# A change to a kernel

A Trainium2 kernel in Tile. Each change is traced through the code before it is run; then its result is given, and at the end why.

## The inputs

From the reference program:

~~~python
D_MODEL = 1024
BATCH = 1
SEQ = 1024
DEPTH = 1
DEC_BATCH = 8
DEC_SEQ = 1
PAST_LEN = 8192
PAGE_SIZE = 128
GDN_HEADS = 4
GDN_HEAD_DIM = 128
GDN_WIDTH = GDN_HEADS * GDN_HEAD_DIM
CONV_W = 4
GDN_CHUNK = 64
S5_WIDTH = D_MODEL - GDN_WIDTH
S5_GROUP = 16
S5_GROUPS = S5_WIDTH // S5_GROUP
S5_STATE = 64
MIX_WIDTH = GDN_WIDTH + S5_WIDTH
D_FF = 4 * D_MODEL
N_PROJ = 3 * GDN_WIDTH + GDN_WIDTH + 2 * GDN_HEADS + S5_WIDTH
DN_ALPHA = (2.0 * DEPTH) ** 0.25
DN_BETA = (8.0 * DEPTH) ** -0.25
NORM_EPS = 1e-6
kernel_name = "hymba_gdn_s5_deepnorm_step"
_first_inputs = setup_inputs
~~~

The reference program's inputs, by name, type and shape:

~~~text
x_prompt: float32 [1, 1024, 1024]
x_sample: float32 [8, 1, 1024]
state_gdn: float32 [1, 8, 4, 128, 128]
state_conv: float32 [1, 8, 3, 1536]
state_ssm_re: float32 [1, 8, 32, 64]
state_ssm_im: float32 [1, 8, 32, 64]
w_in: float32 [1, 1024, 2568]
w_conv: float32 [1, 4, 1536]
gdn_a_log: float32 [1, 4]
gdn_dt_bias: float32 [1, 4]
gdn_norm_w: float32 [1, 128]
s5_a_re: float32 [1, 32, 64]
s5_a_im: float32 [1, 32, 64]
s5_b_re: float32 [1, 32, 64, 16]
s5_b_im: float32 [1, 32, 64, 16]
s5_c_re: float32 [1, 32, 16, 64]
s5_c_im: float32 [1, 32, 16, 64]
s5_d: float32 [1, 512]
s5_log_dt: float32 [1, 32]
w_glu: float32 [1, 512, 512]
b_glu: float32 [1, 512]
w_out: float32 [1, 1024, 1024]
ln1_g: float32 [1, 1024]
ln1_b: float32 [1, 1024]
w_ff1: float32 [1, 1024, 4096]
w_ff2: float32 [1, 4096, 1024]
ln2_g: float32 [1, 1024]
ln2_b: float32 [1, 1024]
~~~

## The kernel

This version passes the check below. Parts that the changes do not touch are left out, as marked.

~~~python
import numpy as np
from contextlib import ExitStack
import concourse.bass as bass
import concourse.bacc as bacc
import concourse.tile as tile
from concourse import mybir
from concourse.bass_utils import run_bass_kernel_spmd
F32 = mybir.dt.float32
F32R = mybir.dt.float32r
AF = mybir.ActivationFunctionType
OP = mybir.AluOpType
PSUM = bass.MemoryType.PSUM
DRAM = bass.MemoryType.DRAM
NT = 1032
NP = 1024
BLK = [(0, 344), (344, 344), (688, 344)]
PBLK = [(0, 384), (384, 384), (768, 264)]
ALPHA = float(2.0 ** 0.25)
TWO_PI = 2.0 * np.pi
class Kernel:
    def __init__(self, ctx, tc, a):
        self.ctx, self.tc, self.nc, self.a = ctx, tc, tc.nc, a
        pool = lambda name, bufs, **k: ctx.enter_context(tc.tile_pool(name=name, bufs=bufs, **k))
        self.cp = pool("consts", 1)
        self.wp = pool("weights", 3)
        self.bp = pool("big", 16)
        self.dp = pool("scratch", 1, space=DRAM)
    def const(self, name, shape, src=None, dt=F32):
        t = self.cp.tile(shape, dt, name=name, tag=name)
        if src is not None:
            self.nc.sync.dma_start(t, self.a[src])
        return t
    def big(self, name, dt=F32, pool=None):
        return (pool or self.bp).tile([128, NT], dt, name=name, tag="big")
    def role(self, name, tag, bufs, dt=F32):
        return self.pa.tile([128, NT], dt, name=name, tag=tag, bufs=bufs)
    def cv(self, name, dt=F32):
        return self.role(name, "cv", 2, dt)
    def qk(self, name, dt=F32):
        return self.role(name, "qkv", 12, dt)
    def zt(self, name):
        return self.zp.tile([128, 384], F32, name=name, tag="zt")
    def psum(self, mm, sm, ch=0):
        if getattr(self, "ps_ctx", None):
            self.ps_ctx.close()
        self.ps_ctx = ExitStack()
        p = lambda name, n: self.ps_ctx.enter_context(
            self.tc.tile_pool(name=name, bufs=n, space=PSUM, reuse_waits="tile"))
        self.mm, self.sm = p("mm", mm), p("sm", sm)
        self.ch = p("ch", ch) if ch else None
    def psm(self, name="ps"):
        return self.sm.tile([128, 512], F32, name=name, tag="sm")
    def pch(self, name="pc"):
        return self.ch.tile([128, 512], F32, name=name, tag="ch")
    def tmp(self, name, n, dt=F32, bufs=2, p=128):
        return self.tp.tile([p, n], dt, name=name, tag=name, bufs=bufs)
    def split(self, src, hi, lo, scale=None, lo_eng=None):
        nc = self.nc
        if scale is None:
            nc.scalar.activation(hi, src, AF.Copy)
            (lo_eng or nc.vector).tensor_tensor(lo, src, hi.bitcast(F32), op=OP.subtract)
        else:
            nc.scalar.activation(hi, src, AF.Copy, scale=scale)
            nc.vector.scalar_tensor_tensor(lo, src, scale, hi.bitcast(F32), op0=OP.mult, op1=OP.subtract)
    def load_w(self, src, pool=None):
        nc = self.nc
        raw = self.wp.tile([128, 512], F32, name="wraw", tag="wraw", bufs=2)
        nc.sync.dma_start(raw, src)
        if pool is None:
            hi = self.wp.tile([128, 512], F32R, name="whi", tag="whi")
            lo = self.wp.tile([128, 512], F32R, name="wlo", tag="wlo")
        else:
            hi, lo = pool
        self.split(raw, hi, lo, lo_eng=self.wlo)
        r = lambda z: z.rearrange("p (k m) -> p k m", m=128)
        return r(hi), r(lo)
    def load_w8(self, src):
        return [self.load_w(src[:, 0:512]), self.load_w(src[:, 512:1024])]
    def dense(self, w, mov, c0, n, ps):
        self.dense_k([(w, mov, c0, n, ps)])
    def dense_k(self, units):
        nc = self.nc
        last = 4 * len(units[0][0]) - 1
        for k in range(last + 1):
            for w, mov, c0, n, ps in units:
                hi, lo = w[k // 4]
                mh, ml = mov[k]
                mh, ml = mh[:, c0:c0 + n], ml[:, c0:c0 + n]
                nc.tensor.matmul(ps, hi[:, k % 4, :], mh, start=(k == 0), stop=False)
                nc.tensor.matmul(ps, hi[:, k % 4, :], ml, start=False, stop=False)
                nc.tensor.matmul(ps, lo[:, k % 4, :], mh, start=False, stop=(k == last))
    def mmps(self, n):
        return self.mm.tile([128, 512], F32, name="mm", tag="mm")[:, :n]
    def load_x(self, k):
        raw = self.cv("xraw")
        self.nc.sync.dma_start(raw, self.a["xT"][k])
        hi, lo = self.big("xhi", F32R), self.big("xlo", F32R)
        self.split(raw, hi, lo)
        self.xs.append((hi, lo))
    def setup(self):
        nc = self.nc
        c = self.const
        wba = self.sp.tile([128, 64], F32, name="wba", tag="wba")
# ... lines 104 to 117 left out
        self.ones = c("ones", [128, 128])
        nc.vector.memset(self.ones, 1.0)
        self.onesd = c("onesd", [128, 128])
        nc.vector.memset(self.onesd, 1.0 / 1024)
        self.mhalf = c("mhalf", [128, 1])
        nc.vector.memset(self.mhalf, -0.5)
        self.phalf = c("phalf", [128, 8])
        nc.vector.memset(self.phalf, 0.5)
        self.sraw = c("sraw", [128, 12, 8])
        self.ncp = c("ncp", [128, 12, 3])
        self.w16h = c("w16h", [128, 8, 16], dt=F32R)
        w3 = wba.rearrange("p (k m) -> p k m", m=8)
        nc.scalar.activation(self.w16h[:, :, 0:8], w3, AF.Copy)
        nc.vector.tensor_tensor(self.w16h[:, :, 8:16], w3, self.w16h[:, :, 0:8].bitcast(F32), op=OP.subtract)
    def ba(self):
        nc = self.nc
        c = self.const
        ab = self.cv("ab")[:16]
        for c0, n in BLK:
            ps = self.mmps(n)[:16]
# ... lines 138 to 142 left out
        pp = self.psm()
        pt = pp[:, :64].rearrange("p (c v) -> p c v", v=8)
        for i in range(8):
            nc.tensor.matmul(pt[:, i, :], ab[:, 128 * i:128 * i + 128], self.e16, start=True, stop=True)
        nc.tensor.matmul(pp[:8, 64:72], ab[:, 1024:1032], self.e16, start=True, stop=True)
        bl = c("bl", [128, 36])
        al = c("al", [128, 36])
        nc.gpsimd.memset(bl[:, 32:36], 0.0)
        nc.gpsimd.memset(al[:, 32:36], 0.0)
        v = nc.vector
        v.tensor_copy(bl[:, :32].rearrange("p (h c) -> p h c", c=8), pt[:, :, 0:4].rearrange("p c h -> p h c"))
        v.tensor_copy(al[:, :32].rearrange("p (h c) -> p h c", c=8), pt[:, :, 4:8].rearrange("p c h -> p h c"))
        v.tensor_copy(bl[:8, 32:36], pp[:8, 64:68])
        v.tensor_copy(al[:8, 32:36], pp[:8, 68:72])
# ... lines 157 to 178 left out
        ps = self.psm()
# ... lines 180 to 198 left out
    def conv_tile(self, t):
        nc = self.nc
        w = self.load_w8(self.a["win"][t])
        raw = self.cv("craw")
        nc.gpsimd.memset(raw[:, 0:3], 0.0)
        for c0, n in BLK:
            ps = self.mmps(n)
            self.dense(w, self.xs, c0, n, ps)
            m = min(n, NP - c0)
            nc.scalar.activation(raw[:, 3 + c0:3 + c0 + m], ps[:, :m], AF.Copy)
            if m < n:
                nc.scalar.activation(self.sraw[:, t, :], ps[:, m:], AF.Copy)
        nc.gpsimd.tensor_scalar(self.ncp[:, t, :], raw[:, 1024:1027], 1.0, None, op0=OP.mult)
        out = self.qk("cx")[:, :NP]
        cw = self.wconv
        nc.scalar.activation(out, raw[:, 0:NP], AF.Copy, scale=cw[:, t, 0:1])
        for j in (1, 2, 3):
            nc.vector.scalar_tensor_tensor(out, raw[:, j:j + NP], cw[:, t, j:j + 1], out, op0=OP.mult, op1=OP.add)
        th = raw[:, 0:NP]
        nc.scalar.activation(th, out, AF.Tanh, scale=0.5)
        nc.scalar.activation(th, th, AF.Identity, bias=self.ones[:, 0:1])
        nc.gpsimd.tensor_tensor(out, th, out, op=OP.mult)
        return out
    def z_tile(self, h):
        nc = self.nc
        w = self.load_w8(self.a["win"][12 + h])
        z = self.big("mixo", pool=self.zpool)
        for c0, n in BLK:
            ps = self.mmps(n)
            self.dense(w, self.xs, c0, n, ps)
            th = self.zt("zt")[:, :n]
            nc.scalar.activation(th, ps, AF.Tanh, scale=0.5)
            nc.vector.scalar_tensor_tensor(z[:, c0:c0 + n], th, 1.0, ps, op0=OP.add, op1=OP.mult)
        return z
    def gdn_prep(self, h, q, k, v, pool):
        nc = self.nc
        V = nc.vector
        uq = []
        for half in range(2):
            p = self.psm()
            for i in range(4):
                c = 4 * half + i
                nc.tensor.transpose(p[:, 128 * i:128 * i + 128], q[:, 128 * c:128 * c + 128], self.ident)
            for i in range(4):
                hc = 8 * h + 4 * half + i
                nc.scalar.activation(self.tmp("junk", 128, bufs=1), p[:, 128 * i:128 * i + 128], AF.Square,
                                     accum_out=self.ssq[:, hc:hc + 1])
            ps = []
            for j in range(2):
                p = self.psm().rearrange("p (c w i) -> p c w i", w=2, i=128)
                ps.append(p)
                for i in range(2):
                    c = 4 * half + 2 * j + i
                    cs = slice(128 * c, 128 * c + 128)
                    nc.tensor.matmul(p[:, i, 0, :], k[:, cs], k[:, cs], start=True, stop=True)
                    nc.tensor.matmul(p[:, i, 1, :], k[:, cs], q[:, cs], start=True, stop=True)
                for i in range(2):
                    hc = 8 * h + 4 * half + 2 * j + i
                    V.scalar_tensor_tensor(self.tmp("junk", 128, bufs=1), p[:, i, 0, :], 1.0, self.ident,
                                           op0=OP.mult, op1=OP.mult, accum_out=self.ssk[:, hc:hc + 1])
            hs = slice(8 * h + 4 * half, 8 * h + 4 * half + 4)
# ... lines 260 to 270 left out
                hc = 8 * h + 4 * half + i
                nc.tensor.transpose(p[:, 128 * i:128 * i + 128], self.gc[:, hc:hc + 1].to_broadcast([128, 128]),
                                    self.ident)
            for i in range(4):
                hc = 8 * h + 4 * half + i
                V.scalar_tensor_tensor(dt[:, i, :], p[:, 128 * i:128 * i + 128], self.gc[:, hc:hc + 1],
                                       self.maskneg, op0=OP.subtract, op1=OP.min)
            nc.scalar.activation(dt, dt, AF.Exp)
            u = self.big("uq", pool=pool)[:, :NP].rearrange("p (c w i) -> p c w i", w=2, i=128)
            for cc in range(4):
                hc = 8 * h + 4 * half + cc
                V.scalar_tensor_tensor(u[:, cc], ps[cc // 2][:, cc % 2], self.s2[:, hc:hc + 1],
                                       dt[:, cc, None, :].to_broadcast([128, 2, 128]),
                                       op0=OP.mult, op1=OP.mult)
            uq.append(u)
        vn = v.rearrange("p (c d) -> p c d", d=128)
        vps = []
        for half in range(2):
            p = self.psm()
            vps.append(p)
            for i in range(4):
                c = 4 * half + i
                nc.tensor.transpose(p[:, 128 * i:128 * i + 128], v[:, 128 * c:128 * c + 128], self.ident)
        for half in range(2):
            for i in range(4):
                c = 4 * half + i
                nc.scalar.activation(vn[:, c, :], vps[half][:, 128 * i:128 * i + 128], AF.Copy,
                                     scale=self.n4[:, 8 * h + c:8 * h + c + 1])
        return vn, uq
    def gdn_invert(self, uqs):
        nc = self.nc
        V = nc.vector
        du = self.dp.tile([16, 4, 32, 32], F32, name="du", tag="du", bufs=2)
        dy = self.dp.tile([16, 4, 32, 32], F32, name="dy", tag="dy", bufs=2)
        for hi in range(2):
            for half in range(2):
                u = uqs[hi][half]
                r = (2 * hi + half) * 4
                for b in range(4):
                    s = slice(32 * b, 32 * b + 32)
                    nc.sync.dma_start(du[r:r + 4, b].rearrange("c j i -> j c i"), u[s, :, 0, s])
                nc.gpsimd.tensor_tensor(u[:, :, 0, :], u[:, :, 0, :],
                                        self.mask32[:, None, :].to_broadcast([128, 4, 128]), op=OP.mult)
        pu = self.cv("pu")[:64, :1024]
        nc.sync.dma_start(pu, du.rearrange("c b j i -> (c b) (j i)"))
        py = self.cv("py")[:64, :1024]
        nc.sync.dma_start(py, self.a["eye32"])
        u3 = pu.rearrange("p (j i) -> p j i", i=32)
        y3 = py.rearrange("p (j i) -> p j i", i=32)
        pt = self.gp.tile([64, 256], F32, name="pt", tag="pt", bufs=1)
        for i in range(31, 0, -1):
            sh = [64, i, 32 - i]
            t3 = pt[:, :i * (32 - i)].rearrange("p (j i) -> p j i", i=32 - i)
            V.tensor_tensor(t3, u3[:, 0:i, i:i + 1].to_broadcast(sh), y3[:, i:i + 1, i:].to_broadcast(sh),
                            op=OP.mult)
            V.tensor_tensor(y3[:, 0:i, i:], y3[:, 0:i, i:], t3, op=OP.subtract)
        nc.sync.dma_start(dy.rearrange("c b j i -> (c b) (j i)"), py)
        return dy
    def gdn_merge(self, uqs, dy):
        nc = self.nc
        V = nc.vector
        lo, up = slice(0, 64), slice(64, 128)
        R = range(2)
        b4 = lambda z: z.rearrange("p (c i) -> p c i", i=128)
        b64 = lambda z: z[:, :256].rearrange("p (c i) -> p c i", i=64)
        for hi in R:
            us = uqs[hi]
            y0 = self.y0
            x0, tt, x1, t64 = [], [], [], []
            for g in R:
                r = (2 * hi + g) * 4
                for b in range(4):
                    s = slice(32 * b, 32 * b + 32)
                    nc.sync.dma_start(y0[g][s, :, s], dy[r:r + 4, b].rearrange("c j i -> j c i"))
            for g in R:
                x0.append(b4(self.tmp("d2", 512)))
                for i in range(4):
                    V.transpose(x0[g][:, i, :], y0[g][:, i, :])
            ps = [b4(self.psm()) for g in R]
            for g in R:
                for i in range(4):
                    nc.tensor.matmul(ps[g][:, i, :], us[g][:, i, 0, :], x0[g][:, i, :], start=True, stop=True)
            for g in R:
                tt.append(b4(self.tmp("d2", 512)))
                nc.scalar.activation(tt[g], ps[g], AF.Copy)
            ps = [b4(self.psm()) for g in R]
            for g in R:
                for i in range(4):
                    nc.tensor.matmul(ps[g][:, i, :], tt[g][:, i, :], y0[g][:, i, :], start=True, stop=True)
            for g in R:
                for s in (lo, up):
                    V.tensor_tensor(us[g][s, :, 0, s], y0[g][s, :, s], ps[g][s, :, s], op=OP.subtract)
            ps = [b4(self.psm()) for g in R]
            for g in R:
                for i in range(4):
                    nc.tensor.transpose(ps[g][lo, i, lo], us[g][lo, i, 0, lo], self.ident[lo, lo])
            for g in R:
                x1.append(b64(self.tmp("x1", 256, p=64)))
                nc.scalar.activation(x1[g], ps[g][lo, :, lo], AF.Copy)
            ps = [b64(self.psm()) for g in R]
            for g in R:
                for i in range(4):
                    nc.tensor.matmul(ps[g][up, i, :], us[g][lo, i, 0, up], x1[g][:, i, :], start=True, stop=True)
            for g in R:
                t64.append(b64(self.tmp("t64", 256)))
                nc.scalar.activation(t64[g][up], ps[g][up], AF.Copy)
            ps = [b64(self.psm()) for g in R]
            for g in R:
                for i in range(4):
                    nc.tensor.matmul(ps[g][lo, i, :], t64[g][up, i, :], us[g][up, i, 0, up], start=True, stop=True)
            for g in R:
                nc.scalar.activation(us[g][lo, :, 0, up], ps[g][lo], AF.Copy, scale=-1.0)
    def gdn_chain(self, heads, qkv, pre, zs):
        nc = self.nc
        V = nc.vector
        S = {h: None for h in heads}
        late = None
        for c in range(8):
            cs = slice(128 * c, 128 * c + 128)
            col = {h: slice(8 * h + c, 8 * h + c + 1) for h in heads}
            u = {h: pre[h][1][c // 4][:, c % 4] for h in heads}
            kd, r, qs, w, o, ps = {}, {}, {}, {}, {}, {}
            p = self.pch()
            for i, h in enumerate(heads):
                nc.tensor.transpose(p[:, 128 * i:128 * i + 128], qkv[h][1][:, cs], self.ident)
            for i, h in enumerate(heads):
                kd[h] = self.tmp("kd", 128, bufs=3)
                nc.scalar.activation(kd[h], p[:, 128 * i:128 * i + 128], AF.Copy, scale=self.edec[:, col[h]])
            for h in heads:
                vn = pre[h][0][:, c, :]
                if c == 0:
                    r[h] = vn
                    continue
                p = self.pch()
                nc.tensor.matmul(p[:, 0:128], qkv[h][1][:, cs], S[h], start=True, stop=True)
                nc.tensor.matmul(p[:, 128:256], qkv[h][0][:, cs], S[h], start=True, stop=True)
                r[h] = self.tmp("gr", 128)
                V.scalar_tensor_tensor(r[h], p[:, 0:128], self.nege[:, col[h]], vn, op0=OP.mult, op1=OP.add)
                qs[h] = self.tmp("gqs", 128)
                nc.scalar.activation(qs[h], p[:, 128:256], AF.Copy, scale=self.egc[:, col[h]])
            for h in heads:
                p = self.pch()
                nc.tensor.matmul(p[:, 0:128], u[h][:, 0, :], r[h], start=True, stop=True)
                w[h] = self.tmp("gw", 128)
                V.tensor_copy(w[h], p[:, 0:128])
            for h in heads:
                ps[h] = p = self.pch()
                nc.tensor.matmul(p[:, 0:128], kd[h], w[h], start=True, stop=True)
                nc.tensor.matmul(p[:, 128:256], u[h][:, 1, :], w[h], start=True, stop=True)
            for h in heads:
                S2 = self.tmp("gS%d" % (h % 2), 128)
                if c:
                    V.scalar_tensor_tensor(S2, S[h], self.egl[:, col[h]], ps[h][:, 0:128], op0=OP.mult, op1=OP.add)
                else:
                    V.tensor_copy(S2, ps[h][:, 0:128])
                S[h] = S2
            for h in heads:
                o[h] = self.tmp("go", 128, bufs=4)
                if c:
                    V.tensor_tensor(o[h], ps[h][:, 128:256], qs[h], op=OP.add)
                else:
                    V.tensor_copy(o[h], ps[h][:, 128:256])
            if late:
                late()
            def late(c=c, cs=cs, col=col, o=o):
                p = self.pch()
                for i, h in enumerate(heads):
                    nc.tensor.transpose(p[:, 128 * i:128 * i + 128], o[h], self.ident)
                for i, h in enumerate(heads):
                    V.scalar_tensor_tensor(zs[h][:, cs], p[:, 128 * i:128 * i + 128], self.gnw, zs[h][:, cs],
                                           op0=OP.mult, op1=OP.mult)
            for h in heads:
                sso = self.tmp("sso", 1)
                nc.scalar.activation(self.tmp("junk", 128, bufs=1), o[h], AF.Square, accum_out=sso)
                nc.gpsimd.tensor_scalar(sso, sso, 1.0 / 128, self.cq[:, col[h]], op0=OP.mult, op1=OP.add)
                nc.gpsimd.tensor_tensor(sso, sso, self.mhalf[:, 0:1], op=OP.pow)
# ... lines 447 to 452 left out
    def gdn_sample(self, zs):
        nc = self.nc
        V = nc.vector
        arena = self.qk("arena")
        used = [0]
        def c(name, shape):
            n = int(np.prod(shape[1:]))
            z = arena[:shape[0], used[0]:used[0] + n]
            used[0] += n
            assert used[0] <= NT
            if len(shape) == 3:
                z = z.rearrange("p (a b) -> p a b", b=shape[2])
            if len(shape) == 4:
                z = z.rearrange("p (a b c) -> p a b c", b=shape[2], c=shape[3])
            return z
# ... lines 468 to 470 left out
        for j in range(4):
            src = hist[:, :, j, :] if j < 3 else self.sraw
            dst = y if j == 0 else t
            V.tensor_tensor(dst, src, cw[:, :, j:j + 1].to_broadcast([128, 12, 8]), op=OP.mult)
            if j:
# ... lines 476 to 493 left out
        nc.tensor.matmul(rn, self.ones[:64, :], rd, start=True, stop=True)
        qk = c("qk_s", [128, 32, 2])
        V.tensor_tensor(qk[:, :, 0], x2[:, 32:64], rn[:, 32:64], op=OP.mult)
        V.scalar_tensor_tensor(qk[:, :, 1], x2[:, 0:32], float(128 ** -0.5), rn[:, 0:32], op0=OP.mult, op1=OP.mult)
        dg = c("dg_s", [8, 2, 4, 8])
        egs = c("egs", [8, 4])
# ... lines 500 to 508 left out
        t32 = c("t32_s", [128, 32])
        V.tensor_tensor(t32, qk[:, :, 0], qk[:, :, 1], op=OP.mult)
        p2 = self.psm()
        nc.tensor.matmul(p2[:, 0:32], self.ones, t32, start=True, stop=True)
        s0 = []
        prow = self.qk("prow")[:, :NP].rearrange("p (a e) -> p a e", e=128)
        pb = [self.psm().rearrange("p (a e) -> p a e", e=128) for _ in range(2)]
        for p in pb:
            V.memset(p, 0.0)
        for h in range(4):
            s = self.big("s0")[:, :NP].rearrange("p (b e) -> p b e", e=128)
            nc.sync.dma_start(s, self.a["sgdn"][h])
            s0.append(s)
            for b in range(8):
                r = 32 * (b % 4)
                nc.tensor.matmul(pb[h // 2][r:r + 2, 2 * (h % 2) + b // 4, :], qk[:, 8 * h + b, :], s[:, b, :],
                                 start=True, stop=True)
        for i in range(2):
# ... lines 527 to 561 left out
        rows = self.zp.tile([96, 384], F32R, name="rows", tag="zt")[:, :256]
# ... lines 563 to 579 left out
    def s5_params(self):
        nc = self.nc
        V, G = nc.vector, nc.gpsimd
        sp = self.sp
        C = lambda name, shape, src=None: self._s5c(name, shape, src)
        are, aim, ldt = C("are", [128, 32], "are"), C("aim", [128, 32], "aim"), C("ldt", [128, 32], "ldt")
        self.h0 = C("h0", [128, 32, 8], "h0")
# ... lines 587 to 598 left out
        V.tensor_tensor(er, are, dt, op=OP.mult)
# ... lines 600 to 602 left out
        MAGIC = 12582912.0
# ... lines 604 to 617 left out
        def renorm(a, b):
            V.tensor_tensor(t1, a, a, op=OP.mult)
            V.tensor_tensor(t2, b, b, op=OP.mult)
            V.tensor_tensor(t1, t1, t2, op=OP.add)
            V.tensor_scalar(m, t1, -0.5, 1.5, op0=OP.mult, op1=OP.add)
            V.tensor_tensor(a, a, m, op=OP.mult)
            V.tensor_tensor(b, b, m, op=OP.mult)
        def cmul(o, a, b, w1, w2, nb=None):
            (orr, oi), (ar, ai), (br, bi) = o, a, b
            V.tensor_tensor(w1, ar, br, op=OP.mult)
            V.tensor_tensor(w2, ai, bi, op=OP.mult)
            V.tensor_tensor(orr, w1, w2, op=OP.subtract)
            V.tensor_tensor(w1, ar, bi, op=OP.mult)
            V.tensor_tensor(w2, ai, br, op=OP.mult)
            V.tensor_tensor(oi, w1, w2, op=OP.add)
# ... lines 633 to 639 left out
        w1, w2 = (sp.tile([128, 32, 16], F32, name="w5", tag="t5", bufs=3) for _ in range(2))
# ... lines 641 to 649 left out
        V.tensor_tensor(t1, are, are, op=OP.mult)
# ... lines 651 to 686 left out
    def _s5c(self, name, shape, src=None):
        t = self.sp.tile(shape, F32, name=name, tag=name, bufs=1)
        if src is not None:
            self.nc.sync.dma_start(t, self.a[src])
        return t
    def stmp(self, name, n):
        return self.sp.tile([128, n], F32, name=name, tag=name, bufs=2)
    def u_tiles(self, ts):
        units, out = [], []
        for t in ts:
            w = self.load_w8(self.a["win"][16 + t])
            for b, (c0, n) in enumerate(BLK):
                units.append((w, self.xs, c0, n, (self.mmps(n) if t == ts[0] else self.psm()[:, :n])))
        return units
    def u_evac(self, ts, units):
        nc = self.nc
        dus = []
        for i, t in enumerate(ts):
# ... lines 705 to 713 left out
            du = self.dp.tile([128, NT], F32, name="us", tag="us", bufs=4)
# ... lines 715 to 717 left out
    def u_tile(self, t):
        units = self.u_tiles([t])
        for u in units:
            self.dense_k([u])
        return self.u_evac([t], units)[0]
    def s5_part(self, t, du):
        nc = self.nc
        V, G = nc.vector, nc.gpsimd
# ... lines 726 to 729 left out
        sb = lambda name, shape, bufs=1: sp.tile(shape, F32, name=name, tag=name, bufs=bufs)
        U = sb("U", [128, 4, 144], 2)
# ... lines 732 to 739 left out
        def load(name, src, sg=None):
            z = sb(name, [128, 4, 16], 2)
            nc.sync.dma_start(z, self.a[src][:, gs, :])
            if sg is not None:
                G.tensor_scalar(z, z, sg, None, op0=OP.mult)
            return z
# ... lines 746 to 758 left out
        sh = [128, 4, 8, 16]
        lr = lambda a, b: self.lpr[:, gs, a:b, None].to_broadcast([128, 4, b - a, 16])
        li = lambda a, b: self.lpi[:, gs, a:b, None].to_broadcast([128, 4, b - a, 16])
        bc = lambda z, k: z[:, :, None, :].to_broadcast([128, 4, k, 16])
        t5 = lambda: sb("t5", [128, 4, 8, 16], 3)
        nat, tm = t5(), t5()
        V.tensor_tensor(nat, lr(0, 8), bc(Bb, 8), op=OP.mult)
# ... lines 766 to 787 left out
        MT = sb("MT", [128, 4, 128], 2)
        G.memset(MT, 0.0)
        kt = sp.tile([16, 4, 128], F32, name="kt", tag="t5", bufs=3)
# ... lines 791 to 796 left out
        for s in range(8):
            nc.sync.dma_start(MT[16 * (7 - s):16 * (7 - s) + 16, :, 16 * s:128], kt[:, :, 0:128 - 16 * s])
        cs, sn = sb("cs", sh), sb("sn", sh)
        hi = lambda i: self.phi[i][:, gs, :, None].to_broadcast(sh)
        lo = lambda i: self.plo[i][:, gs, None, :].to_broadcast(sh)
        tm = t5()
        V.tensor_tensor(cs, hi(0), lo(0), op=OP.mult)
        G.tensor_tensor(tm, hi(1), lo(1), op=OP.mult)
        V.tensor_tensor(cs, cs, tm, op=OP.subtract)
        tm = t5()
        V.tensor_tensor(sn, hi(0), lo(1), op=OP.mult)
        G.tensor_tensor(tm, hi(1), lo(0), op=OP.mult)
# ... lines 809 to 822 left out
        for j in range(2):
# ... lines 824 to 838 left out
            nc.scalar.activation(self.glast[:, g0 + 2 * j:g0 + 2 * j + 2], b2[:, :, 127], AF.Copy)
            nc.scalar.activation(Hc[:, :, 128:136], self.h0[:, g0 + 2 * j:g0 + 2 * j + 2, :], AF.Copy)
            y = self.psm()[:, :272].rearrange("p (g m) -> p g m", m=136)
            for i in range(2):
# ... lines 843 to 850 left out
        for s in range(8):
            nc.sync.dma_start(yv[s], ge[16 * s:16 * s + 16, :, 0:128])
        nc.sync.dma_start(self.ysd[t // 2][rows, NP:NT].rearrange("(g c) b -> c g b", c=16), ge[0:16, :, 128:136])
    def s5_states(self):
        nc = self.nc
        V = nc.vector
        C = lambda name, shape: self._s5c(name, shape)
        ps = self.psm()
# ... lines 859 to 863 left out
        w = self.sp.tile([128, 32, 8], F32, name="ssmw", tag="t5", bufs=3)
        ih0 = self.sp.tile([128, 32, 8], F32, name="ih0", tag="t5", bufs=3)
        nc.sync.dma_start(ih0, self.a["h0s"])
        V.tensor_scalar(ih0, ih0, self.sgn, None, op0=OP.mult)
        V.tensor_tensor(w, self.lpr[:, :, 1:2].to_broadcast([128, 32, 8]), self.h0, op=OP.mult)
        V.tensor_tensor(self.hinS, self.hinS, w, op=OP.add)
        V.tensor_tensor(w, self.lpi[:, :, 1:2].to_broadcast([128, 32, 8]), ih0, op=OP.mult)
        V.tensor_tensor(self.hinS, self.hinS, w, op=OP.add)
        nc.sync.dma_start(self.a["ssm_s"], self.hinS)
    def glu(self):
        nc = self.nc
        V = nc.vector
        ys = []
        raws = []
        for t in range(4):
            raw = self.big("ysr")
            nc.sync.dma_start(raw, self.ysd[t])
            nc.scalar.activation(raw, raw, AF.Gelu_apprx_tanh)
            hi, lo = self.big("ysh", F32R), self.big("ysl", F32R)
            self.split(raw, hi, lo)
            ys.append((hi, lo))
            raws.append(raw)
        for n_ in range(4):
            w = [self.load_w(self.a["wglu"][n_])]
            for c0, n in PBLK:
                ps = self.mmps(n)
                self.dense(w, ys, c0, n, ps)
                th = self.zt("zt")[:, :n]
                nc.scalar.activation(th, ps, AF.Tanh, scale=0.5, bias=self.bgh[:, n_:n_ + 1])
                rw = raws[n_][:, c0:c0 + n]
                V.scalar_tensor_tensor(rw, th, 1.0, rw, op0=OP.add, op1=OP.mult)
        return raws
    def glu_split(self, raws):
        out = []
        for n_ in range(4):
            new = (lambda m: self.qk(m, F32R), lambda m: self.big(m, F32R, self.gp),
                   lambda m: self.big(m, F32R, self.gp), lambda m: self.cv(m, F32R))[n_]
            hi, lo = new("msh"), new("msl")
            out.append((hi, lo))
            h3, l3 = (z[:, :NP].rearrange("p (c s) -> p c s", s=8) for z in (hi, lo))
            self.split(raws[n_][:, :NP].rearrange("p (s c) -> p c s", c=128), h3, l3, scale=0.5)
            self.split(raws[n_][:, NP:NT], hi[:, NP:NT], lo[:, NP:NT], scale=0.5)
        return out
    def layer_norm(self, acc, c0, n, gi, emit):
        nc = self.nc
        V, G = nc.vector, nc.gpsimd
        cs = slice(c0, c0 + n)
        def tree(items, name):
            s = self.tmp(name, 344)[:, :n]
            s2 = self.tmp(name + "b", 344)[:, :n]
            V.tensor_tensor(s, items[0], items[1], op=OP.add)
            G.tensor_tensor(s2, items[2], items[3], op=OP.add)
            V.tensor_tensor(s, s, items[4], op=OP.add)
            V.tensor_tensor(s, s, items[5], op=OP.add)
            G.tensor_tensor(s2, s2, items[6], op=OP.add)
            V.tensor_tensor(s, s, items[7], op=OP.add)
            V.tensor_tensor(s, s, s2, op=OP.add)
            return s
# ... lines 922 to 924 left out
        ds, sqs = [], None
        s2 = self.tmp("lnq", 344, bufs=1)[:, :n]
        for i in range(8):
            d = acc[i][:, cs]
            V.tensor_tensor(d, d, mean, op=OP.subtract)
            if i == 0:
                nc.scalar.activation(s2, d, AF.Square)
            else:
                sq = self.tmp("lnsq", 344)[:, :n]
                nc.scalar.activation(sq, d, AF.Square)
                (G if i % 2 else V).tensor_tensor(s2, s2, sq, op=OP.add)
            ds.append(d)
        pv = self.psm()
# ... lines 938 to 940 left out
            m = min(128, n - 128 * j)
            nc.tensor.matmul(pv[:m, j:j + 1], s2[:, 128 * j:128 * j + m], self.onesd[:, 0:1], start=True, stop=True)
            V.tensor_scalar(rs[:m, j:j + 1], pv[:m, j:j + 1], 1e-6, None, op0=OP.add)
            G.tensor_tensor(rs[:m, j:j + 1], rs[:m, j:j + 1], self.mhalf[:m, 0:1], op=OP.pow)
        rb = self.psm()[:, :n]
        for j in range(nch):
            m = min(128, n - 128 * j)
            nc.tensor.transpose(rb[:, 128 * j:128 * j + m], rs[:m, j:j + 1].to_broadcast([m, 128]),
                                self.ident[:m, :m])
        for i in range(8):
            x = self.zt("lnx")[:, :n]
            V.tensor_tensor(x, ds[i], rb, op=OP.mult)
            emit(i, x, self.lnp[:, gi, i:i + 1], self.lnp[:, gi + 1, i:i + 1])
    def run(self):
        nc, tc = self.nc, self.tc
        V, G = nc.vector, nc.gpsimd
        pool = lambda name, bufs, **k: tc.tile_pool(name=name, bufs=bufs, reuse_waits="tile", **k)
        self.pa = self.ctx.enter_context(pool("phase", 1, side="right"))
        self.ysd = self.dp.tile([4, 128, NT], F32, name="ysd", tag="ysd")
        self.xs = []
        self.wlo = nc.gpsimd
        self.psum(3, 5)
        sp_ctx = pool("s5", 1)
        self.sp = sp_ctx.__enter__()
        w = []
        ps = []
        for t in (0, 1):
            w.append([None, None])
        units = []
        w[0][0] = self.load_w(self.a["win"][16][:, 0:512])
        self.load_x(0)
        w[1][0] = self.load_w(self.a["win"][17][:, 0:512])
        for k in (1, 2, 3):
            self.load_x(k)
        w[0][1] = self.load_w(self.a["win"][16][:, 512:1024])
        self.load_x(4)
        w[1][1] = self.load_w(self.a["win"][17][:, 512:1024])
        for k in (5, 6, 7):
            self.load_x(k)
        for t in (0, 1):
            for c0, n in BLK:
                units.append((w[t], self.xs, c0, n, (self.mmps(n) if t == 0 else self.psm()[:, :n])))
        self.setup()
        self.bgh = self.const("bgh", [128, 4])
        V.tensor_scalar(self.bgh, self.bglu, 0.5, None, op0=OP.mult)
        self.jmat = self.const("jmat", [128, 128], "jmat")
        self.s5_params()
        self.dense_k(units)
        dus = self.u_evac((0, 1), units)
        self.ba()
        qkv, zs = {}, {}
        conv = lambda h: [self.conv_tile(4 * p + h) for p in range(3)]
        for t in range(4):
            self.s5_part(2 * t, dus[t])
            if t < 2:
                dus.append(self.u_tile(2 + t))
            self.s5_part(2 * t + 1, dus[t])
            qkv[t] = conv(t)
        self.s5_states()
        sp_ctx.__exit__(None, None, None)
        self.psum(2, 3, 3)
        self.zp = self.ctx.enter_context(pool("common", 4))
        z_ctx = pool("zs", 4)
        self.zpool = z_ctx.__enter__()
        with pool("gdn", 4) as self.gp:
            self.tp = self.gp
            self.y0 = [self.gp.tile([128, 4, 128], F32, name="y0%d" % i, tag="y0%d" % i, bufs=1) for i in range(2)]
            for y in self.y0:
                G.memset(y, 0.0)
            prep = lambda pair, pl: {h: self.gdn_prep(h, *qkv[h], pl) for h in pair}
            pre = prep((0, 1), self.gp)
            uq = [pre[h][1] for h in (0, 1)]
            dy = self.gdn_invert(uq)
            for h in range(4):
                zs[h] = self.z_tile(h)
            pre.update(prep((2, 3), self.bp))
            uq2 = [pre[h][1] for h in (2, 3)]
            dy2 = self.gdn_invert(uq2)
            self.gdn_merge(uq, dy)
            self.gdn_chain((0, 1), qkv, pre, zs)
            raws = self.glu()
            self.gdn_merge(uq2, dy2)
            mixs = self.glu_split(raws)
            self.gdn_sample(zs)
            self.gdn_chain((2, 3), qkv, pre, zs)
            acc = self.out1(mixs)
        mixo = self.mixo(zs)
        z_ctx.__exit__(None, None, None)
        self.lp = self.ctx.enter_context(pool("big2", 1))
        self.tp = self.lp
        self.wlo = nc.vector
        self.psum(5, 3)
        x1 = self.out2(mixo, acc)
        self.ff(acc, x1)
    def slot(self, name, pool, tag, bufs):
        return pool.tile([128, NT], F32R, name=name, tag=tag, bufs=bufs)
    def x1slot(self, name, which):
        if which == "L":
            return self.slot(name, self.lp, "x1", 6)
        return {"Q": self.qk, "C": self.cv, "B": self.big}[which](name, F32R)
    def mixo(self, zs):
        out = []
        for h in range(4):
            hi, lo = self.big("moh", F32R), self.big("mol", F32R)
            self.split(zs[h], hi, lo, scale=0.5)
            out.append((hi, lo))
        return out
    def out1(self, mixs):
        nc = self.nc
        acc = []
        for n_ in range(8):
            w = [self.load_w(self.a["wout"][1, n_])]
            ac = self.big("acc")
            for c0, n in BLK:
                ps = self.mmps(n)
                self.dense(w, mixs, c0, n, ps)
                xr = self.zt("xr")[:, :n]
                nc.sync.dma_start(xr, self.a["xT"][n_][:, c0:c0 + n])
                nc.vector.scalar_tensor_tensor(ac[:, c0:c0 + n], xr, ALPHA, ps,
                                               op0=OP.mult, op1=OP.add)
            acc.append(ac)
        return acc
    def resident(self, src, slots):
        ws = []
        for n_ in range(8):
            z = slots[n_]
            ws.append([self.load_w(src[n_], pool=(z[:, 0:512], z[:, 512:1024]))])
        return ws
    def out2(self, mixo, acc):
        nc = self.nc
        V, G = nc.vector, nc.gpsimd
        ws = self.resident(self.a["wout"][0], [self.qk("wr", F32R) for _ in range(8)])
        x1 = []
        for b, (c0, n) in enumerate(BLK):
            for n_ in range(8):
                ps = self.mmps(n)
                self.dense(ws[n_], mixo, c0, n, ps)
                V.tensor_tensor(acc[n_][:, c0:c0 + n], acc[n_][:, c0:c0 + n], ps, op=OP.add)
            slots = [self.x1slot("x1", w) for w in ("QQQQCC", "LLLLLL", "BBBBBB")[b]]
# ... lines 1080 to 1082 left out
            def emit(i, x, g, bb):
                nc.scalar.activation(x, x, AF.Identity, scale=g, bias=bb)
                hi, lo = xb[i]
                V.tensor_copy(hi, x)
                G.tensor_tensor(lo, x, hi.bitcast(F32), op=OP.subtract)
                V.tensor_scalar(acc[i][:, c0:c0 + n], x, ALPHA, None, op0=OP.mult)
            self.layer_norm(acc, c0, n, 0, emit)
        return x1
    def ff(self, acc, x1):
        nc = self.nc
        V, G = nc.vector, nc.gpsimd
        cnt = 0
        for gr in range(8):
            hs = []
            for f in range(4):
                w = self.load_w8(self.a["wff1"][4 * gr + f])
                hh, hl = ((self.qk(m, F32R) if cnt % 5 < 4 else self.slot(m, self.lp, "h", 2)) for m in ("hh", "hl"))
                cnt += 1
                hs.append((hh, hl))
# ... lines 1102 to 1110 left out
            if gr < 7:
                for n_ in range(8):
                    w = [self.load_w(self.a["wff2"][gr, n_])]
                    for c0, n in BLK:
                        ps = self.mmps(n)
                        self.dense(w, hs, c0, n, ps)
                        V.tensor_tensor(acc[n_][:, c0:c0 + n], acc[n_][:, c0:c0 + n], ps, op=OP.add)
            else:
                ws = self.resident(self.a["wff2"][gr], [self.x1slot("wr", w) for w in "QQQQLLLL"])
                for c0, n in BLK:
# ... lines 1121 to 1124 left out
                    def emit(i, x, g, b):
                        nc.scalar.activation(x, x, AF.Identity, scale=g, bias=b)
                        nc.sync.dma_start(self.a["yT"][i][:, c0:c0 + n], x)
                    self.layer_norm(acc, c0, n, 2, emit)
def _layout(inp):
    f = lambda n: np.asarray(inp[n])
    o = {}
    x = np.concatenate([f("x_prompt")[0], f("x_sample")[:, 0]], axis=0)
    o["xT"] = x.T.reshape(8, 128, NT)
    w = f("w_in")[0]
    def tiles(w, kt):
        k, n = w.shape
        return w.reshape(k // (128 * kt), kt, 128, n // 128, 128).transpose(0, 3, 2, 1, 4).reshape(
            k // (128 * kt), n // 128, 128, kt * 128)
    o["win"] = tiles(np.concatenate([w[:, :2048], w[:, 2056:]], axis=1), 8)[0]
    o["wba"] = w[:, 2048:2056].reshape(8, 128, 8).transpose(1, 0, 2).reshape(128, 64)
    o["wglu"] = tiles(f("w_glu")[0], 4)[0]
    o["wout"] = tiles(f("w_out")[0], 4)
    o["wff1"] = tiles(f("w_ff1")[0], 8)[0]
    o["wff2"] = tiles(f("w_ff2")[0], 4)
    o["wconv"] = f("w_conv")[0].reshape(4, 12, 128).transpose(2, 1, 0)
    o["hist"] = f("state_conv")[0].reshape(8, 3, 12, 128).transpose(3, 2, 1, 0)
    rep = lambda v: np.broadcast_to(np.concatenate([np.repeat(v, 8), v]), (128, 36))
    o["dtb"] = rep(f("gdn_dt_bias")[0])
    o["alog"] = rep(f("gdn_a_log")[0])
    o["gnw"] = f("gdn_norm_w")[0].reshape(128, 1)
    o["bglu"] = f("b_glu")[0].reshape(4, 128).T
    o["lnp"] = np.stack([f(n)[0].reshape(8, 128).T for n in ("ln1_g", "ln1_b", "ln2_g", "ln2_b")], axis=1)
    o["sgdn"] = f("state_gdn")[0].transpose(1, 2, 0, 3)
    two = lambda p, q: np.concatenate([p, q], axis=0)
    are, aim = f("s5_a_re")[0].T, f("s5_a_im")[0].T
    o["are"], o["aim"] = two(are, are), two(aim, aim)
    o["ldt"] = np.broadcast_to(f("s5_log_dt")[0], (128, 32))
    br, bi = (f(n)[0].transpose(1, 0, 2) for n in ("s5_b_re", "s5_b_im"))
    o["bnat"], o["bswp"] = two(br, bi), two(bi, br)
    cr, ci = (f(n)[0].transpose(2, 0, 1) for n in ("s5_c_re", "s5_c_im"))
    o["cnat"], o["cswp"] = two(cr, ci), two(ci, cr)
    hr, hi = (f(n)[0].transpose(2, 1, 0) for n in ("state_ssm_re", "state_ssm_im"))
    o["h0"], o["h0s"] = two(hr, hi), two(hi, hr)
    d = f("s5_d")[0].reshape(32, 16)
    dsk = np.zeros((16, 32, 16), np.float32)
    dsk[np.arange(16), :, np.arange(16)] = d.T
    o["dsk"] = dsk
    i = np.arange(128)
    o["ident"] = np.eye(128)
    o["tri"] = i[:, None] <= i[None, :]
    o["maskneg"] = np.where(i[:, None] <= i[None, :], 0.0, -200.0)
    o["mask32"] = i[:, None] // 32 < i[None, :] // 32
    o["e16"] = np.concatenate([np.eye(8), np.eye(8)], axis=0)
    o["e96"] = np.concatenate([np.eye(32)] * 3, axis=0)
    o["eye32"] = np.broadcast_to(np.eye(32).reshape(1, 1024), (64, 1024))
    j = np.zeros((128, 128))
    j[np.arange(64, 128), np.arange(64)] = -1.0
    j[np.arange(64), np.arange(64, 128)] = 1.0
    o["jmat"] = j
    return {k: np.ascontiguousarray(v, dtype=np.float32) for k, v in o.items()}
_OUT = {"yT": (8, 128, NT), "gdn_p": (4, 128, 128), "conv_p": (128, 12, 3), "ssm_p": (128, 32),
        "gdn_s": (4, 128, 8, 128), "conv_s": (128, 12, 3, 8), "ssm_s": (128, 32, 8)}
def build(nc, arrays):
    a = {k: nc.dram_tensor("in_" + k, v.shape, F32, kind="ExternalInput").ap() for k, v in arrays.items()}
    for k, s in _OUT.items():
        a[k] = nc.dram_tensor("out_" + k, s, F32, kind="ExternalOutput").ap()
    with tile.TileContext(nc, schedule_with_timeline_sim=True) as tc:
        with ExitStack() as ctx:
            k = Kernel(ctx, tc, a)
            k.run()
            k.ps_ctx.close()
def finish(r):
    yT = np.asarray(r["yT"]).reshape(1024, NT)
    y = yT.T
    conv_p = np.asarray(r["conv_p"]).transpose(2, 1, 0).reshape(1, 1, 3, 1536)
    conv_s = np.asarray(r["conv_s"]).transpose(3, 2, 1, 0).reshape(1, 8, 3, 1536)
    sp = np.asarray(r["ssm_p"])
    ss = np.asarray(r["ssm_s"])
    c = np.ascontiguousarray
    return (c(y[None, :NP]), c(y[NP:, None]), np.asarray(r["gdn_p"])[None, None], c(conv_p),
            c(sp[:64].T)[None, None], c(sp[64:].T)[None, None],
            c(np.asarray(r["gdn_s"]).transpose(2, 0, 1, 3))[None], c(conv_s),
            c(ss[:64].transpose(2, 1, 0))[None], c(ss[64:].transpose(2, 1, 0))[None])
def kernel(**inputs):
    arrays = _layout(inputs)
    nc = bacc.Bacc("TRN2", target_bir_lowering=False, num_devices=1)
    build(nc, arrays)
    r = run_bass_kernel_spmd(nc, [{"in_" + k: v for k, v in arrays.items()}], core_ids=[0])
    return finish({k: r.results[0]["out_" + k] for k in _OUT})
~~~

## The check

Each version is built for the chip and then run in the instruction-level simulator with its race detector on. The run must end, and the outputs must be finite and agree with the reference within bounds. A version can fail by a data race, a semaphore race, a deadlock, NaN or inf, wrong values, a read of memory that it has not written, or a refusal by the build. The simulator fills memory that was never written with NaN and refuses most reads of bytes that still belong to an earlier tile. Tile gives a tile its slot at its first write; tiles of one tag take their slots in the order in which the code first writes them, while other ready work may be reordered; a deadlock over slots is found when the kernel is built.

## Change 1, to the kernel above

~~~diff
--- before.py
+++ after.py
@@ -222,20 +222,19 @@
     def z_tile(self, h):
         nc = self.nc
         w = self.load_w8(self.a["win"][12 + h])
-        z = self.big("mixo", pool=self.zpool)
         for c0, n in BLK:
             ps = self.mmps(n)
             self.dense(w, self.xs, c0, n, ps)
             th = self.zt("zt")[:, :n]
             nc.scalar.activation(th, ps, AF.Tanh, scale=0.5)
-            nc.vector.scalar_tensor_tensor(z[:, c0:c0 + n], th, 1.0, ps, op0=OP.add, op1=OP.mult)
-        return z
+            nc.vector.scalar_tensor_tensor(th, th, 1.0, ps, op0=OP.add, op1=OP.mult)
+            nc.sync.dma_start(self.zd[h][:, c0:c0 + n], th)
     def gdn_prep(self, h, q, k, v, pool):
         nc = self.nc
         V = nc.vector
         uq = []
         for half in range(2):
-            p = self.psm()
+            p = self.pch()
             for i in range(4):
                 c = 4 * half + i
                 nc.tensor.transpose(p[:, 128 * i:128 * i + 128], q[:, 128 * c:128 * c + 128], self.ident)
@@ -286,7 +285,7 @@
         vn = v.rearrange("p (c d) -> p c d", d=128)
         vps = []
         for half in range(2):
-            p = self.psm()
+            p = self.pch()
             vps.append(p)
             for i in range(4):
                 c = 4 * half + i
@@ -300,9 +299,9 @@
     def gdn_invert(self, uqs):
         nc = self.nc
         V = nc.vector
-        du = self.dp.tile([16, 4, 32, 32], F32, name="du", tag="du", bufs=2)
-        dy = self.dp.tile([16, 4, 32, 32], F32, name="dy", tag="dy", bufs=2)
-        for hi in range(2):
+        du = self.dp.tile([32, 4, 32, 32], F32, name="du", tag="du")
+        dy = self.dp.tile([32, 4, 32, 32], F32, name="dy", tag="dy")
+        for hi in range(4):
             for half in range(2):
                 u = uqs[hi][half]
                 r = (2 * hi + half) * 4
@@ -311,22 +310,22 @@
                     nc.sync.dma_start(du[r:r + 4, b].rearrange("c j i -> j c i"), u[s, :, 0, s])
                 nc.gpsimd.tensor_tensor(u[:, :, 0, :], u[:, :, 0, :],
                                         self.mask32[:, None, :].to_broadcast([128, 4, 128]), op=OP.mult)
-        pu = self.cv("pu")[:64, :1024]
+        pu = self.cv("pu")[:, :1024]
         nc.sync.dma_start(pu, du.rearrange("c b j i -> (c b) (j i)"))
-        py = self.cv("py")[:64, :1024]
+        py = self.cv("py")[:, :1024]
         nc.sync.dma_start(py, self.a["eye32"])
         u3 = pu.rearrange("p (j i) -> p j i", i=32)
         y3 = py.rearrange("p (j i) -> p j i", i=32)
-        pt = self.gp.tile([64, 256], F32, name="pt", tag="pt", bufs=1)
+        pt = self.gp.tile([128, 256], F32, name="pt", tag="pt", bufs=1)
         for i in range(31, 0, -1):
-            sh = [64, i, 32 - i]
+            sh = [128, i, 32 - i]
             t3 = pt[:, :i * (32 - i)].rearrange("p (j i) -> p j i", i=32 - i)
             V.tensor_tensor(t3, u3[:, 0:i, i:i + 1].to_broadcast(sh), y3[:, i:i + 1, i:].to_broadcast(sh),
                             op=OP.mult)
             V.tensor_tensor(y3[:, 0:i, i:], y3[:, 0:i, i:], t3, op=OP.subtract)
         nc.sync.dma_start(dy.rearrange("c b j i -> (c b) (j i)"), py)
         return dy
-    def gdn_merge(self, uqs, dy):
+    def gdn_merge(self, uqs, dy, h0):
         nc = self.nc
         V = nc.vector
         lo, up = slice(0, 64), slice(64, 128)
@@ -338,7 +337,7 @@
             y0 = self.y0
             x0, tt, x1, t64 = [], [], [], []
             for g in R:
-                r = (2 * hi + g) * 4
+                r = (2 * (h0 + hi) + g) * 4
                 for b in range(4):
                     s = slice(32 * b, 32 * b + 32)
                     nc.sync.dma_start(y0[g][s, :, s], dy[r:r + 4, b].rearrange("c j i -> j c i"))
@@ -956,6 +955,7 @@
         V, G = nc.vector, nc.gpsimd
         pool = lambda name, bufs, **k: tc.tile_pool(name=name, bufs=bufs, reuse_waits="tile", **k)
         self.pa = self.ctx.enter_context(pool("phase", 1, side="right"))
+        self.zd = self.dp.tile([4, 128, NT], F32, name="zd", tag="zd")
         self.ysd = self.dp.tile([4, 128, NT], F32, name="ysd", tag="ysd")
         self.xs = []
         self.wlo = nc.gpsimd
@@ -1000,32 +1000,28 @@
         sp_ctx.__exit__(None, None, None)
         self.psum(2, 3, 3)
         self.zp = self.ctx.enter_context(pool("common", 4))
-        z_ctx = pool("zs", 4)
-        self.zpool = z_ctx.__enter__()
-        with pool("gdn", 4) as self.gp:
+        with pool("gdn", 8) as self.gp:
             self.tp = self.gp
             self.y0 = [self.gp.tile([128, 4, 128], F32, name="y0%d" % i, tag="y0%d" % i, bufs=1) for i in range(2)]
             for y in self.y0:
                 G.memset(y, 0.0)
-            prep = lambda pair, pl: {h: self.gdn_prep(h, *qkv[h], pl) for h in pair}
-            pre = prep((0, 1), self.gp)
-            uq = [pre[h][1] for h in (0, 1)]
+            pre = {h: self.gdn_prep(h, *qkv[h], self.gp) for h in range(4)}
+            uq = [pre[h][1] for h in range(4)]
             dy = self.gdn_invert(uq)
             for h in range(4):
-                zs[h] = self.z_tile(h)
-            pre.update(prep((2, 3), self.bp))
-            uq2 = [pre[h][1] for h in (2, 3)]
-            dy2 = self.gdn_invert(uq2)
-            self.gdn_merge(uq, dy)
+                self.z_tile(h)
+            for h in range(4):
+                zs[h] = self.big("zs")
+                nc.sync.dma_start(zs[h], self.zd[h])
+            self.gdn_merge(uq[0:2], dy, 0)
             self.gdn_chain((0, 1), qkv, pre, zs)
             raws = self.glu()
-            self.gdn_merge(uq2, dy2)
+            self.gdn_merge(uq[2:4], dy, 2)
             mixs = self.glu_split(raws)
             self.gdn_sample(zs)
             self.gdn_chain((2, 3), qkv, pre, zs)
             acc = self.out1(mixs)
-        mixo = self.mixo(zs)
-        z_ctx.__exit__(None, None, None)
+            mixo = self.mixo(zs)
         self.lp = self.ctx.enter_context(pool("big2", 1))
         self.tp = self.lp
         self.wlo = nc.vector
@@ -1172,7 +1168,7 @@
     o["mask32"] = i[:, None] // 32 < i[None, :] // 32
     o["e16"] = np.concatenate([np.eye(8), np.eye(8)], axis=0)
     o["e96"] = np.concatenate([np.eye(32)] * 3, axis=0)
-    o["eye32"] = np.broadcast_to(np.eye(32).reshape(1, 1024), (64, 1024))
+    o["eye32"] = np.broadcast_to(np.eye(32).reshape(1, 1024), (128, 1024))
     j = np.zeros((128, 128))
     j[np.arange(64, 128), np.arange(64)] = -1.0
     j[np.arange(64), np.arange(64, 128)] = 1.0
~~~

### Trace

1. The diff, hunk by hunk.
 - `z_tile`: drops `z` from `self.zpool`. Each block's result is formed in place in a `zt` tile and sent by DMA to `self.zd[h][:, c0:c0 + n]`.
 - `gdn_prep`: the `q` transposes and the `v` transposes move from `psm` (PSUM tag `sm`) to `pch` (tag `ch`).
 - `gdn_invert`: DRAM `du` and `dy` become `[32, 4, 32, 32]` with one buffer. The loop covers four heads. `pu`, `py`, `pt` and `sh` go from 64 to 128 partitions.
 - `gdn_merge`: gains `h0`; the row is `r = (2 * (h0 + hi) + g) * 4`.
 - `run`: adds DRAM `zd [4, 128, NT]`. The `zs` pool goes and `gdn` has 8 default slots. All four preps come first, then one invert. `zs[h] = self.big("zs")` is loaded from `zd`. `mixo` moves inside the `with`.
 - `_layout`: `eye32` becomes 128 rows.

2. `z_tile` operands. The vector instruction reads `th` from SBUF and `ps` from PSUM and writes `th` elementwise with identical shapes; that is one PSUM tensor input, which the Trainium skill allows on its PSUM page. The blocks (0, 344), (344, 344), (688, 344) cover 0 to 1031, so `zd[h]` is fully written before `nc.sync.dma_start(zs[h], self.zd[h])` reads it. `zd` is a tile of the DRAM pool, so the read depends on the three writes by tile tracking. No unwritten byte is read.

3. Indices of the invert. With `hi` 0..3 and `half` 0..1, `r` is 0 first, 12 at (1, 1), 28 last, so rows 28..31 end the 32. `(c b)` gives 32 * 4 = 128 rows, matching `pu` with 128 partitions and 1024 columns. At i = 31, `t3` is 31 * 1 columns; at i = 16, 16 * 16 = 256, exactly `pt`'s width; at i = 1, 31. `eye32` supplies 128 rows of 1024. Shapes agree.

4. Indices of the merge. `h0 = 0` gives r = 0, 4, 8, 12; `h0 = 2` gives 16, 20, 24, 28. These match the rows that invert wrote for heads 0..3, since `uq` is built in head order. `uq[2:4]` with local `hi` 0, 1 maps onto heads 2, 3. `dy` has one buffer and is allocated once, so the second merge reads intact rows.

5. PSUM slots. `self.psum(2, 3, 3)` gives eight one-bank slots. Can `gdn_prep` starve itself? In a half, the `q` tile takes a `ch` slot and is released after the four Square activations. The two `ps` tiles hold two `sm` slots until `u` is formed, and the printed part of the decay path uses another tile `p` whose allocation is in the omitted lines. At the end `vps` holds two `ch` slots of three. Nothing printed asks for a fourth of either tag.

6. Slots of `gdn`'s tag `big`. Eight `uq` tiles (4 heads, 2 halves) fill its 8 slots. `glu_split` takes four more for n_ = 1, 2. By then the first merge and `gdn_chain((0, 1), ...)` come earlier in the code, so four `uq` tiles are released with no dependence on the new ones. That request is met. On space, this tag grew by four slots of 1032 * 4 = 4128 bytes while the removed `zs` pool had four of the same size; `pt` keeps its bytes per partition.

7. Slots of `self.bp`, tag `big`, 16 in all (`self.bp = pool("big", 16)`; `big()` defaults to it). `xs` holds 8 pairs = 16. The first `zs` tile waits for an `xs` tile to end; its last readers are the matmuls of `z_tile`, whose output goes to `zt` and `zd`, not to `bp`. So no cycle arises there: `xs` drains and four `zs` tiles enter.

8. `bp` during `glu`. `zs` 4, then 4 `ysr`, 4 `ysh`, 4 `ysl` make 16. This fits exactly. After the GLU matmuls the eight split tiles are released; after `glu_split` the four `raws` go. `gdn_sample` adds four `s0`, and those are read within that function as printed, leaving `zs` alive because chain (2, 3) still scales `zs[h]` and `mixo` reads all four heads.

9. `bp` in `out1` and `mixo`. `ac = self.big("acc")` is made eight times, and each `acc` is read again in `out2`. With `zs` that is 4 + 8 = 12. Then `mixo` runs `hi, lo = self.big("moh", F32R), self.big("mol", F32R)` and `self.split(zs[h], hi, lo, scale=0.5)` per head. In `split` with a scale, the activation writes `hi` from `src`, and then the vector instruction writes `lo` reading both `src` and `hi`. So `zs[h]` ends only at the instruction that first writes `lo`.
 - h = 0: 12 + 2 = 14 at the peak, 13 after `zs[0]` ends.
 - h = 1: 15, then 14.
 - h = 2: 16, then 15.
 - h = 3: `moh` makes 16; `mol` needs a seventeenth.

10. Can any of those 16 be released before `mol` of head 3? They are 8 `acc`, 4 `moh`, 3 `mol` and `zs[3]`. `acc` tiles are read and written in `out2` (`V.tensor_tensor(acc[n_][...], acc[n_][...], ps, op=OP.add)`), after `self.dense(ws[n_], mixo, c0, n, ps)`. That dense runs over all `mov[k]`, k = 0..3, so it needs head 3's `lo`. The first seven `mixo` tiles are likewise read by every `dense` of `out2`, last in block 2. `zs[3]` is released only by the instruction waiting for the slot. Every holder therefore waits on `mol` of head 3, and it waits on them.

11. Does reordering loosen this? Tiles of one tag are first written in code order, so `acc` precedes `moh` and `mol`. No other `bp` request lies between. The former arrangement had `zs` in its own pool, so `bp` then held 8 + 8 = 16 at this point, exactly full; moving `zs` into `bp` adds the one extra that remains at head 3. Omitted lines of `gdn_sample` could only hold more of this tag, never add slots.

12. Weighing. Indices, PSUM, DRAM staging and the pool totals close on the printed lines. The remaining fault is the demand for 17 live tiles from 16 slots at the last `mixo` split, which holds on every schedule and would be met while the kernel is built. The forecast is a slot deadlock.

Verdict before the run: it deadlocks (chance of passing: 4 in 100).

### Result

The version deadlocked.

~~~text
DeadlockException: Deadlock detected!
Tile mol_6638 (needed by I-6640, InstTensorScalarPtr from kernel.py::64) is waiting for a slot of tag 'big' of pool 'big' (bufs=16); all of that tag's slots are held by acc_6191, acc_6246, acc_6301, acc_6356, acc_6411, acc_6466, acc_6521, acc_6576, moh_6625, moh_6629, moh_6633, moh_6637, mol_6626, mol_6630, mol_6634, zs_4448.
Tile wraw_7583 (needed by I-7584, InstDMACopy from kernel.py::68) is waiting for a slot of tag 'wraw' (without tag= or offset=, a tile's tag is its name) of pool 'weights' (bufs=2); all of that tag's slots are held by wraw_7476, wraw_7577.
Tile mm_6764 (needed by I-6765, InstMatmult from kernel.py::89) is waiting for a slot of tag 'mm' (without tag= or offset=, a tile's tag is its name) of pool 'mm' (bufs=5); all of that tag's slots are held by mm_6694, mm_6708, mm_6722, mm_6736, mm_6750.
Tile whi_7478 (needed by I-7480, InstActivation from kernel.py::60) is waiting for a slot of tag 'whi' (without tag= or offset=, a tile's tag is its name) of pool 'weights' (bufs=3); all of that tag's slots are held by whi_7365, whi_7371, whi_7472.
If the tiles on a line above must be live at the same time, raise bufs= for their tag or give some of them another tag.
  line 1203, in kernel: build(nc, arrays)
  line 1183, in build: with tile.TileContext(nc, schedule_with_timeline_sim=True) as tc:
~~~

## Trying a fix

Steps 9 and 10 found it: `mol_6638` is head 3's `lo`, and the 16 holders of `big` are eight `acc`, four `moh`, three `mol` and `zs_4448`. A repair must end every `zs` before the last `acc`; splitting before `out1` does so without another slot.

~~~diff
--- before.py
+++ after.py
@@ -1021,6 +1021,6 @@
             self.gdn_sample(zs)
             self.gdn_chain((2, 3), qkv, pre, zs)
+            mixo = self.mixo(zs)
             acc = self.out1(mixs)
-            mixo = self.mixo(zs)
         self.lp = self.ctx.enter_context(pool("big2", 1))
         self.tp = self.lp
~~~

The splits now peak at 9 tiles of `big` (`zs[3]` and eight outputs), and 8 `acc` then bring the live total to exactly 16. The first `acc` write must follow chain (2, 3), but that chain uses `ch` and asks for no `mm`, so waiting `out1` blocks cannot hold it up. Buffer sizes do not change. The margin is nil, and a fault hidden behind the deadlock, in space or in the omitted lines, remains possible. Chance of passing: 86 in 100.

The patched version passed the check.

The run confirms that the reordered code builds and passes; it was not run on a chip. The patch cures the slot cycle but adds more order than needed: every `acc` now waits for all splits, so none is written until chain (2, 3) has finished with `zs`, though the first matmuls of `out1` may still run before that. "A repair must end every `zs`" is too strong: giving some of these tiles another tag, as the message suggests, might also avoid the seventeenth tile. `mixo` after the seventh `acc` would also peak at 16, untested.

## Why change 1 failed

The rule comes from the message and the check: a tile needs a free slot at its first write, and a cycle over slots stops the build. In `split`, the source is still read by the instruction that first writes `lo`, so source and both outputs are live together. Before the change, `zs` stood in its own pool, and that overlap cost tag `big` nothing.

On a chip. The build stops while the instructions are being ordered, so no program exists and nothing reaches a chip.

The trace in hindsight. The forecast was right, by the real cause. Steps 9 and 10 decided it. Steps 5 and 8 rested partly on left-out lines of `gdn_prep` and `gdn_sample`. The message settles that no further tile of tag `big` was held at the stop. The pass of the patched version bears out indices, PSUM slots and DRAM staging together for the simulator, though no run tested one of those hunks alone. The trace named no second fault, and none showed.

To carry over. When tiles move from their own pool into a shared tag, recount that tag's live tiles at every later point up to their last access, read or write, counting a source tile as held until the last instruction that accesses it, even when that instruction first writes the new tile.
